# A change to a kernel

A Trainium2 kernel in raw Bass. Each change is traced through the code before it is run; then its result is given, and at the end why.

## The inputs

From the reference program:

~~~python
D_MODEL = 2048
BATCH = 1
SEQ = 256
DEPTH = 1
CHUNK = 64
RET_WIDTH = D_MODEL // 2
RET_HEADS = 8
RET_HEAD_DIM = RET_WIDTH // RET_HEADS
SSM_WIDTH = D_MODEL - RET_WIDTH
SSM_GROUP = 16
SSM_GROUPS = SSM_WIDTH // SSM_GROUP
SSM_STATE = 64
D_FF = -(-8 * D_MODEL // (3 * 256)) * 256
IN_WIDTH = 4 * RET_WIDTH + SSM_WIDTH
ROPE_BASE = 10000.0
EPS = 1e-6
kernel_name = "hybrid_retention_s5_block"
_drawn_inputs = setup_inputs
def setup_inputs(seed: int = 0) -> dict:
    key = jax.random.key(seed)
    ks = jax.random.split(key, 24)
    f32 = jnp.float32
    L = DEPTH
    def nrm(k, shape, scale):
        return jax.random.normal(k, shape, f32) * scale
    def gain(k, shape):
        return 1.0 + 0.02 * jax.random.normal(k, shape, f32)
    n = jnp.arange(SSM_STATE, dtype=f32)
    return {
        "x": nrm(ks[0], (BATCH, SEQ, D_MODEL), 1.0),
        "norm_mix_g": gain(ks[1], (L, D_MODEL)),
        "w_in": nrm(ks[2], (L, D_MODEL, IN_WIDTH), D_MODEL ** -0.5),
        "ret_gn_g": gain(ks[3], (L, RET_WIDTH)),
        "ssm_a_re": -0.5 + 0.01 * nrm(ks[4], (L, SSM_GROUPS, SSM_STATE), 1.0),
        "ssm_a_im": math.pi * n + 0.01 * nrm(ks[5], (L, SSM_GROUPS, SSM_STATE), 1.0),
        "ssm_log_dt": jax.random.uniform(ks[6], (L, SSM_GROUPS), f32, math.log(1e-3), math.log(1e-1)),
        "ssm_b_re": nrm(ks[7], (L, SSM_GROUPS, SSM_STATE, SSM_GROUP), (2 * SSM_GROUP) ** -0.5),
        "ssm_b_im": nrm(ks[8], (L, SSM_GROUPS, SSM_STATE, SSM_GROUP), (2 * SSM_GROUP) ** -0.5),
        "ssm_c_re": nrm(ks[9], (L, SSM_GROUPS, SSM_GROUP, SSM_STATE), (2 * SSM_STATE) ** -0.5),
        "ssm_c_im": nrm(ks[10], (L, SSM_GROUPS, SSM_GROUP, SSM_STATE), (2 * SSM_STATE) ** -0.5),
        "ssm_d": nrm(ks[11], (L, SSM_WIDTH), 1.0),
        "ssm_w_glu": nrm(ks[12], (L, SSM_WIDTH, SSM_WIDTH), SSM_WIDTH ** -0.5),
        "ssm_b_glu": nrm(ks[13], (L, SSM_WIDTH), 0.01),
        "ssm_out_g": gain(ks[14], (L, SSM_WIDTH)),
        "w_out": nrm(ks[15], (L, D_MODEL, D_MODEL), D_MODEL ** -0.5),
        "norm_ffn_g": gain(ks[16], (L, D_MODEL)),
        "w_gate": nrm(ks[17], (L, D_MODEL, D_FF), D_MODEL ** -0.5),
        "w_up": nrm(ks[18], (L, D_MODEL, D_FF), D_MODEL ** -0.5),
        "w_down": nrm(ks[19], (L, D_FF, D_MODEL), D_FF ** -0.5),
        "norm_final_g": gain(ks[20], (D_MODEL,)),
    }
def setup_inputs(seed=0):
    import zlib
    import numpy as np
    out = dict(_drawn_inputs(seed))
    spreads = {}
    factors = {'norm_mix_g': 2.801,
     'ret_gn_g': 54.652,
     'ssm_a_re': 200.0,
     'ssm_b_glu': 45.616,
     'ssm_out_g': 100.96,
     'norm_ffn_g': 18.974,
     'norm_final_g': 23.685,
     'ssm_a_im': 44.008,
     'ssm_log_dt': 45.848,
     'ssm_b_re': 61.48,
     'ssm_b_im': 60.192,
     'ssm_c_re': 60.696,
     'ssm_c_im': 61.384}
    for name, (base, spread) in spreads.items():
        noise = np.random.default_rng([zlib.crc32(name.encode()), seed]).standard_normal(out[name].shape)
        drawn = base * np.exp(spread * noise) if base else spread * noise
        out[name] = __import__('jax').numpy.asarray(drawn.astype(out[name].dtype))
    for name, factor in factors.items():
        out[name] = (out[name] * factor).astype(out[name].dtype)
    return out
~~~

## The kernel

This version passes the check below. Parts that the changes do not touch are left out, as marked.

~~~python
from contextlib import ExitStack
import numpy as np
import concourse.bass as bass
from concourse import mybir
P = 128
D_MODEL = 2048
SEQ = 256
TOK = SEQ // P
CHUNK = 64
HEADS = 8
HEAD_DIM = 128
RET_W = D_MODEL // 2
GROUPS, STATE, CH = 64, 64, 16
# ... lines 14 to 18 left out
LOC, NCH = 8, 32
KPAD = 2 * LOC - 1
RAW = 4
SPL = 4
CK = 2 * NCOL
GRP = KB // 2
# ... lines 25 to 40 left out
V_MIX, V_FFN, V_BGLU, V_OUTG, V_RETG, V_SGN, V_TURN, V_COUNT = 0, 16, 32, 40, 48, 56, 58, 59
N_VEC = V_COUNT + 32
BG = 8
NB = GROUPS // BG
HALF = GROUPS // 2
HB = NB // 2
CBUF, TBUF = 3, 2
PARAM_AT = 9
# ... lines 49 to 77 stand in the diff
SIDE_FIRST = (GLU0 + 3, GLU0 + 4)
SIDE_FIRST_LOW = (GLU0 + 4,)
WARM = 4
def build(nc, A, out):
    ctx = ExitStack()
    def sb(name, shape, dt=F32):
        return ctx.enter_context(nc.sbuf_tensor(name, shape, dt))
    def overlay(*layers):
        made, size = {}, 0
        for layer in layers:
            with ExitStack() as scope:
                for name, shape, dt in layer:
                    made[name] = scope.enter_context(nc.sbuf_tensor(name, shape, dt))
                size = max(size, sum(4 * int(np.prod(s[1:])) for _, s, _ in layer))
        sb("room_" + layers[0][0][0], [P, size // 4])
        return made
    def sem(name):
        return ctx.enter_context(nc.semaphore(name))
    with ctx:
        raw = sb("raw", [P, RAW, CK])
        w_hi = sb("w_hi", [P, SPL, CK], F32R)
        w_lo = sb("w_lo", [P, SPL, CK], F32R)
        actA_hi = sb("actA_hi", [P, 8, SEQ], F32R)
        actA_lo = sb("actA_lo", [P, 8, SEQ], F32R)
        m = overlay(
# ... lines 103 to 106 left out
        m = overlay([("x2", [P, TOK, D_MODEL], F32)],
                    [("state", [P, GROUPS, NCH], F32), ("swapped", [P, GROUPS, NCH], F32)],
                    [("below_kT", [P, GROUPS, NCH], F32), ("kT", [P, HEADS, SEQ], F32)],
                    [("warm", [P, NCOL], F32)])
        x2, state, swapped, kT, warm = (m[k] for k in ("x2", "state", "swapped", "kT", "warm"))
        m = overlay([("qT", [P, HEADS, SEQ], F32)], [("u_tok", [P, TOK, 1024], F32)],
                    [("cosA", [P, HALF, NCH], F32), ("sinA", [P, HALF, NCH], F32)])
        qT, u_tok, cosA, sinA = m["qT"], m["u_tok"], m["cosA"], m["sinA"]
        ret = qT
        m = overlay([("u_loc", [P, GROUPS, NCH], F32)],
                    [("ffE_hi", [P, 4, SEQ], F32R), ("ffE_lo", [P, 4, SEQ], F32R)])
        u_loc, ffE_hi, ffE_lo = (m[k] for k in ("u_loc", "ffE_hi", "ffE_lo"))
        m = overlay(
            [("v", [P, TOK, RET_W], F32), ("sg", [P, TOK, RET_W], F32)],
            [("below_uT", [P, TOK, RET_W], F32), ("uT", [P, 8, SEQ], F32)],
            [("below_cosB", [P, TOK, RET_W], F32), ("cosB", [P, HALF, NCH], F32), ("sinB", [P, HALF, NCH], F32)],
            [("below_y1", [P, TOK, RET_W], F32), ("y1", [P, 2, LOC, HB, 2, CH], F32)],
# ... lines 124 to 126 left out
        v, sg, uT, x_tok, g_final = (m[k] for k in ("v", "sg", "uT", "x_tok", "g_final"))
        cos, sin, y1 = (cosA, m["cosB"]), (sinA, m["sinB"]), m["y1"]
        m = overlay(
            [("b_im", [P, GROUPS, CH], F32), ("above_b_im", [P, 2, GROUPS, CH], F32), ("b_re", [P, GROUPS + 1, CH], F32),
             ("c", [P, 2, GROUPS, CH], F32), ("pr", [P, LOC + 1, GROUPS], F32), ("pi", [P, LOC + 1, GROUPS], F32)],
# ... lines 132 to 137 left out
        sb("to_128", [P, 16])
        m = overlay(
            [("cl", [P, CBUF, BG, LOC + 1, CH], F32), ("k_tab", [P, TBUF, BG, P], F32),
             ("decays", [P, HALF, NCH], F32)],
            [("below_wb_t", [P, BG, LOC + 1, CH], F32), ("wb_t", [P, BG, LOC, CH], F32), ("above_wb_t", [P, P], F32),
             ("wb0", [P, BG, LOC, CH], F32), ("below_wb1", [P, P], F32),
             ("wb1", [P, BG, LOC, CH], F32), ("wb2", [P, BG, LOC, CH], F32)],
# ... lines 145 to 154 left out
        m = overlay(
            [("wbT", [P, 2, BG, P], F32)],
            [("dec", [P, 2, TOK, SEQ], F32), ("sT", [P, 2, TOK, SEQ], F32)],
        )
        wbT, dec, sT = (m[k] for k in ("wbT", "dec", "sT"))
        cl_t = sb("cl_t", [P, BG, LOC + 1, CH])
        kst = sb("kst", [P, 2, 2, KPAD * CH])
        vec = sb("vec", [P, N_VEC])
        ident = sb("ident", [P, P])
        ones = sb("ones", [P, 1])
        par = sb("par", [P, 3, GROUPS])
# ... lines 166 to 172 stand in the diff
        ss = sb("ss", [P, 5, TOK])
        ss4 = sb("ss4", [P, 2, 4, TOK])
        rstd = sb("rstd", [P, 5, TOK])
        bn = sb("bn", [P, 2 * HEADS, 6])
        mv = sb("mv", [P, 2 * HEADS, 2])
        rv = sb("rv", [P, 2 * HEADS])
        rret = sb("rret", [P, 2 * HEADS])
        ps = ctx.enter_context(nc.psum_tensor("ps", [P, 8, NCOL], F32))
        R_MIX, R_SSM, R_FFN, R_FIN = range(4)
        u_dram = nc.dram_tensor("u_scratch", (RET_W, SEQ), F32, kind="Internal").ap()
        k_dram = nc.dram_tensor("k_scratch", (NB, 2, P, KPAD * CH), F32, kind="Internal").ap()
# ... lines 184 to 186 left out
        d_u = [sem(f"d_u{i}") for i in range(2)]
        d_xtok = [sem(f"d_xtok{i}") for i in range(TOK)]
        d_b, d_c = sem("d_b"), sem("d_c")
        d_swap = [sem(f"d_swap{i}") for i in range(2)]
        d_swap_back = [sem(f"d_swap_back{i}") for i in range(2)]
        d_dec = [sem(f"d_dec{i}") for i in range(2)]
        d_ktab = [sem(f"d_ktab{i}") for i in range(TBUF)]
        d_kst = [sem(f"d_kst{i}") for i in range(2)]
        d_vec, d_par, d_rope, d_dsk, d_ident, d_xres, d_gfin, d_out = (sem(n) for n in (
            "d_vec", "d_par", "d_rope", "d_dsk", "d_ident", "d_xres", "d_gfin", "d_out"))
        names = (
            "high_done low_done pe_done xh_ready xl_ready proj_free dve_step pool_step angles_ready turn_step decays_ready scanned state_ready "
# ... lines 199 to 205 stand in the diff
        S = {n: sem(n) for n in names}
        block = ctx.enter_context(nc.Block())
        def in_col(n):
            return IN_COLS[n // GRP]
        def chunk_source(n):
            if n < GLU0:
                c, k = in_col(n), 2 * (n % GRP)
# ... lines 213 to 227 left out
        def h2(kb, part):
            if kb < 8:
                return (actA_hi, actA_lo)[part][:, kb, :]
            return (h2B_hi, h2B_lo)[part][:, kb - 8, :]
        def act_block(kb, part):
            if kb < 8:
                return (actA_hi, actA_lo)[part][:, kb, :]
            return (actB_hi, actB_lo)[part][:, kb - 8, :]
        def wide(x, k):
            return x[:, k].unsqueeze(2).to_broadcast([P, GROUPS, CH])
        def s5_group(b):
            return slice(BG * b, BG * (b + 1))
# ... lines 240 to 248 left out
        def _(sp):
            def load(n, src, turn=None):
                slot = n % RAW
                if turn is not None:
                    sp.wait_ge(S["low_done"], turn * TURN + (n - RAW + 1))
                elif n >= RAW:
                    sp.wait_ge(S["low_done"], n - RAW + 1)
                glu = turn is None and GLU0 <= n < RET0
                sp.dma_start((raw4 if glu else raw2)[:, slot], src).then_inc(d_raw[slot], 16)
            def load_decay(h):
                if h < 2:
                    sp.wait_ge(S["v_mm"], NB)
                else:
                    sp.wait_ge(S["sT_ready"], h - 1)
                sp.dma_start(dec[:, h % 2], A["decay"][h]).then_inc(d_dec[h % 2], 16)
            def before(n):
                if n < KB // 2:
                    sp.dma_start(xT[:, 2 * n:2 * n + 2], A["xT"][:, 2 * n:2 * n + 2]).then_inc(d_xT[n], 16)
                for t in range(TOK):
                    if n == 6 + 2 * t:
                        sp.dma_start(x_tok[:, t], A["x_tok"][:, t]).then_inc(d_xtok[t], 16)
                if n == 9:
                    sp.dma_start(ident[:], A["ident"]).then_inc(d_ident, 16)
                if n == 10:
                    sp.dma_start(b_re[:, 0:GROUPS], A["bc"][:, 0]).then_inc(d_b, 16)
                    sp.dma_start(b_im[:], A["bc"][:, 1]).then_inc(d_b, 16)
                if n == 13:
                    sp.dma_start(c_tab[:], A["bc"][:, 2:4]).then_inc(d_c, 16)
# ... lines 277 to 283 stand in the diff
                        load_decay(h)
                if n == GLU0 + 9:
                    sp.wait_ge(S["y1T_mm"], 4)
                    sp.wait_ge(S["score_mm"], HEADS)
                    sp.dma_start(x2[:], A["x_tok"]).then_inc(d_xres, 16)
            for n in range(LOOP0):
                before(n)
                load(n, chunk_source(n))
            sp.wait_ge(S["ret_ready"], 2)
            sp.dma_start(g_final[:], A["g_final"]).then_inc(d_gfin, 16)
            with sp.Fori(0, FG - 1) as j:
# ... lines 295 to 308 left out
            for i in range(3):
                t, h = divmod(i, 2)
                sp.wait_ge(S["fin_ready"], i + 1)
                sp.dma_start(out[:, t, 1024 * h:1024 * (h + 1)], x_gain[:, t, 1024 * h:1024 * (h + 1)]
                             ).then_inc(d_out, 16)
            sp.wait_ge(d_out, 64)
        @block.scalar
        def _(act):
            def high(n, turn=None, at=None):
# ... lines 318 to 326 left out
                nc.scalar.activation(w_hi[:, s % SPL], raw[:, s % RAW], ACT.Copy).then_inc(S["high_done"], 1)
            def xh(r):
# ... lines 329 to 331 left out
                for kb in (2 * r, 2 * r + 1):
                    nc.scalar.activation(act_block(kb, 0), xT[:, kb], ACT.Copy, scale=vec[:, V_MIX + kb:V_MIX + kb + 1]
# ... lines 334 to 337 left out
            nc.scalar.activation(half[:, 0:1], warm[:, 0:1], ACT.Copy).then_inc(S["table_ready"], 1)
            def ret_out(p):
                act.wait_ge(S["head_mm"], 2 * p + 2)
                nc.scalar.activation(ret[:, 2 * p:2 * p + 2].rearrange("p h s -> p (h s)"), ps[:, 7],
                                     ACT.Copy).then_inc(S["out_free"], 1)
# ... lines 343 to 354 left out
            def qk_evac(i):
# ... lines 356 to 359 left out
                nc.scalar.activation(dst.rearrange("p (a b) s -> p a (b s)", a=2), ps[:, 4:6], ACT.Copy
                                     ).then_inc(S["qk_free"], 1)
            def side(n):
# ... lines 363 to 368 left out
                    nc.scalar.activation(ps[:, 4:8], x_tok[:, t].rearrange("p (a b) -> p a b", a=4), ACT.Square,
                                         accum_out=ss[:, R_MIX, t:t + 1]).then_inc(S["ss_ready"], 1)
                if n == 16:
                    act.wait_ge(d_c, 16)
                    for x, scale in ((0, vec[:, V_SGN + 1:V_SGN + 2]), (1, -1.0)):
                        c_flat = c_tab[:, x].rearrange("p g c -> p (g c)")
                        nc.scalar.activation(c_flat, c_flat, ACT.Copy, scale=scale).then_inc(S["c_ready"], 1)
                if n == 8:
# ... lines 377 to 383 stand in the diff
                    if gi == 0:
                        act.wait_ge(S["rstd_mix_ready"], 1)
                    act.wait_ge(S["pe_done"], GRP * (gi + 1))
                    for t in range(TOK):
                        src = ps[:, 2 * (gi % 2) + t]
                        scale = rstd[:, R_MIX, t:t + 1]
                        half_ = (c % 2) * NCOL
                        if c >= 8:
                            dst, func = u_tok[:, t, half_:half_ + NCOL], ACT.Copy
                        elif c >= 6:
                            dst, func = sg[:, t, half_:half_ + NCOL], ACT.Silu
                        elif c >= 4:
                            dst, func = v[:, t, half_:half_ + NCOL], ACT.Copy
                        else:
                            dst, func = qs[:, t], ACT.Copy
                            if gi == 4 and t == 0:
                                act.wait_ge(S["wb_ready"], NB)
                            if t == 0 and gi > 4:
                                act.wait_ge(S["qr_ready"], gi - 4)
                        if gi == 8 and t == 0:
                            act.wait_ge(S["y1T_mm"], 4)
                        nc.scalar.activation(dst, src, func, scale=scale).then_inc(S["proj_free"], 1)
                for h in range(2):
                    if n == U_TR[h] + 4:
                        act.wait_ge(S["uT_mm"], h + 1)
                        nc.scalar.activation(uT[:, 4 * h:4 * h + 4].rearrange("p (a b) s -> p a (b s)", a=2),
                                             ps[:, 4:6], ACT.Copy).then_inc(S["u_copied"], 1)
                for b in range(NB):
                    if n == WB_AT[b]:
                        if b == 0:
                            act.wait_ge(d_b, 32)
                        if b >= 3:
                            act.wait_ge(S["wb_mm"], b - 2)
                        nc.scalar.activation(wb[b % 3][:, :, 0], b_re[:, s5_group(b)], ACT.Copy
                                             ).then_inc(S["wb0_ready"], 1)
                    if n == TR_AT[b] + 4:
                        act.wait_ge(S["wb_mm"], b + 1)
                        if b >= 2:
# ... lines 422 to 434 stand in the diff
                            act.wait_ge(S["const_ready"], 1)
                        if b >= 2:
                            act.wait_ge(d_kst[b % 2], 16 * (b // 2))
                        nc.scalar.activation(kst_w[:, b % 2, :, LOC - 1:], ps[:, 6, 0:2 * P]
                                             .rearrange("p (h d c) -> p h d c", h=2, c=CH), ACT.Copy
                                             ).then_inc(S["kpsum_free"], 1)
                    if n == Y_AT[b] + 4:
                        act.wait_ge(S["y_mm"], b + 1)
                        if b == 0:
                            act.wait_ge(S["state_ready"], 2)
                        nc.scalar.activation(y1[:, b // HB, :, b % HB].rearrange("p j a c -> p a j c"),
                                             ps[:, Y_BANK[b], 0:2 * P].rearrange("p (a j c) -> p a j c", a=2, j=LOC),
                                             ACT.Gelu_apprx_tanh).then_inc(S["y1_ready"], 1)
                for h in range(2):
                    if n == TURN_AT[h]:
                        turn_tables(h)
                    if n == DECAYS_AT[h]:
# ... lines 452 to 456 left out
                        nc.scalar.activation(decays[:, :, 1:], scr[:, 0, HALF * h:HALF * (h + 1)].unsqueeze(2)
                                             .to_broadcast([P, HALF, NCH - 1]), ACT.Copy
                                             ).then_inc(S["decays_ready"], 1)
                for i in range(4):
                    if n == QK_TR[i] + 4:
                        qk_evac(i)
                    if n == HEAD_AT[2 * i + 1] + 4:
                        ret_out(i)
                    if n == Y1T_OUT[i]:
                        y1T_out(i)
                for h in range(2):
                    if n == Y1T_AT[h]:
                        act.wait_ge(S["y1T_ready"], 2 * h + 2)
                        act.wait_ge(S["y_mm"], NB)
                        nc.scalar.activation(y1T_parts[h][0][:], y1T[:, 4 * h:4 * h + 4], ACT.Copy
                                             ).then_inc(S["y1T_hi_ready"], 1)
# ... lines 473 to 483 left out
            def y1T_out(r):
                h, part = divmod(r, 2)
                act.wait_ge(S["y1T_mm"], r + 1)
                if r == 0:
                    act.wait_ge(S["cl_ready"], NB)
                dst = y1T[:, 4 * h:4 * h + 4].rearrange("p q (j k) -> p j q k", j=LOC)
                nc.scalar.activation(dst[:, 4 * part:4 * part + 4].rearrange("p j q k -> p q j k"),
                                     ps[:, (7, 6)[h]].rearrange("p (j q k) -> p q j k", j=4, q=4), ACT.Copy
                                     ).then_inc(S["y1T_ready"], 1)
            def glu_pair(p):
                act.wait_ge(S["pe_done"], GLU0 + GLU_END[p])
                for j in range(2):
                    c8 = 2 * p + j
                    nc.scalar.activation(zT[:, c8], ps[:, 2 * (p % 2) + j, 0:SEQ], ACT.Sigmoid,
                                         bias=vec[:, V_BGLU + c8:V_BGLU + c8 + 1]).then_inc(S["sig_ready"], 1)
            def glu_half(q):
# ... lines 500 to 502 left out
                for c in range(4):
                    c8 = 4 * q + c
                    nc.scalar.activation(actB_hi[:, c8], zT[:, c8], ACT.Copy,
                                         scale=vec[:, V_OUTG + c8:V_OUTG + c8 + 1]).then_inc(S["ssm_hi"], 1)
            def ret_high(q):
                for p in (2 * q, 2 * q + 1):
                    act.wait_ge(S["retT_mm"], p + 1)
                    for h in range(2):
                        nc.scalar.activation(actA_hi[:, 2 * p + h], ps[:, 4 + p, SEQ * h:SEQ * (h + 1)], ACT.Copy,
                                             scale=vec[:, V_RETG + 2 * p + h:V_RETG + 2 * p + h + 1]
                                             ).then_inc(S["ret_hi"], 1)
            def h2_high(c):
                act.wait_ge(S["h2_mm"], c + 1)
                for k in range(4):
                    kb = 4 * c + k
                    src = ps[:, 4 + 2 * (c % 2) + k // 2, SEQ * (k % 2):SEQ * (k % 2 + 1)]
                    nc.scalar.activation(h2(kb, 0), src, ACT.Copy, scale=vec[:, V_FFN + kb:V_FFN + kb + 1]
# ... lines 520 to 542 left out
            def ffT_high(count):
                act.wait_ge(S["ffT_mm"], count)
                nc.scalar.activation(ffT_hi[:].rearrange("p (a b) s -> p a (b s)", a=2), ps[:, 4:6], ACT.Copy
# ... lines 546 to 550 left out
            def turn(j, last=False):
                for c in range(SPL, TURN + SPL):
# ... lines 553 to 556 left out
                    if last and c == 2 * GRP + 8:
                        act.wait_ge(S["ffT_mm"], FG)
                        nc.scalar.activation(ffE_hi[:].rearrange("p (a b) s -> p a (b s)", a=2), ps[:, 0:2], ACT.Copy
# ... lines 560 to 575 left out
            nc.scalar.activation(x_gain[:, 1, 1024:2048], x_gain[:, 1, 1024:2048], ACT.Copy, scale=rstd[:, R_FIN, 1:2]
# ... lines 577 to 580 left out
        def _(dve):
            steps = [0]
            def link(ins):
                steps[0] += 1
                ins.then_inc(S["dve_step"], 1)
# ... lines 586 to 613 left out
            def angles():
# ... lines 615 to 623 left out
                link(ts(scr[:, 11], scr[:, 10], LOC / (2 * np.pi), None, ALU.mult))
# ... lines 625 to 658 left out
            def s5_powers(done):
# ... lines 660 to 663 left out
                tr = cl_t[:].rearrange("p g d c -> p (g d c)")[:, 0:4 * GROUPS].rearrange("p (a g) -> p a g", a=4)
                ti = cl_t[:].rearrange("p g d c -> p (g d c)")[:, 4 * GROUPS:8 * GROUPS].rearrange(
                    "p (a g) -> p a g", a=4)
                complex_mul(pr[:, done + 1:2 * done + 1], pi[:, done + 1:2 * done + 1],
                            pr[:, 1:done + 1], pi[:, 1:done + 1], times(pr, done, done), times(pi, done, done),
                            tr[:, 0:done], ti[:, 0:done])
# ... lines 670 to 674 left out
            def of_groups(x, b, n):
                return x[:, s5_group(b)].unsqueeze(2).to_broadcast([P, BG, n, CH])
            def of_powers(x, b, first, n):
                return x[:, first:first + n, s5_group(b)].rearrange("p d g -> p g d").unsqueeze(3).to_broadcast(
                    [P, BG, n, CH])
            def wb_table(b):
# ... lines 681 to 687 left out
                tt(o, of_groups(b_re, b, LOC - 1), of_powers(pr, b, 1, LOC - 1), ALU.mult)
                link(tt(t, of_groups(b_im, b, LOC - 1), of_powers(pi, b, 1, LOC - 1), ALU.mult))
                tt(o, o, t, ALU.add).then_inc(S["wb_ready"], 1)
            def input_factors():
                p_r, p_i = pr[:], pi[:]
                t = cl_t[:].rearrange("p g d c -> p (g d c)").rearrange("p (x d g) -> p x d g", x=2, g=GROUPS)
                def every(x):
                    return scr[:, x].unsqueeze(1).to_broadcast([P, LOC + 1, GROUPS])
# ... lines 696 to 701 left out
            def angle_table(h):
# ... lines 703 to 707 left out
                link(tt(c[:], scr[:, 2, HALF * h:HALF * (h + 1)].unsqueeze(2).to_broadcast([P, HALF, NCH]),
                        vec[:, V_COUNT:V_COUNT + NCH].unsqueeze(1).to_broadcast([P, HALF, NCH]), ALU.mult))
                link(ts(flat(s[:]), flat(c[:]), MAGIC, None, ALU.add))
                stt(flat(c[:]), flat(s[:]), -MAGIC, flat(c[:]), ALU.add, ALU.subtract).then_inc(S["angles_ready"], 1)
            def scan_states(h):
                dve.wait_ge(d_swap[h], 32)
# ... lines 714 to 731 left out
            def cl_table(b):
# ... lines 733 to 737 left out
                if b == 2:
                    dve.wait_ge(S["wb_mm"], NB)
                if b >= CBUF:
                    dve.wait_ge(S["y_mm"], b - CBUF + 1)
                tt(o, of_groups(c_tab[:, 0], b, LOC + 1), of_powers(pr, b, 0, LOC + 1), ALU.mult)
                link(tt(cl_t[:], of_groups(c_tab[:, 1], b, LOC + 1), of_powers(pi, b, 0, LOC + 1), ALU.mult))
                tt(o, o, cl_t[:], ALU.add).then_inc(S["cl_ready"], 1)
            def rotate(i):
                if i == 0:
                    dve.wait_ge(d_rope, 16)
                dve.wait_ge(S["proj_free"], 2 * (4 + i) + 2)
                if i:
                    dve.wait_ge(S["qk_mm"], i)
                four = [P, 4, HEAD_DIM]
                x = [qs[:, t].rearrange("p (h d) -> p h d", h=4) for t in range(TOK)]
                y = [qr[:, t].rearrange("p (h d) -> p h d", h=4) for t in range(TOK)]
                for t in range(TOK):
                    last = tt(y[t], x[t], rope[:, t, 0].unsqueeze(1).to_broadcast(four), ALU.mult)
                for t in range(TOK):
                    for a in range(2):
                        lo_, hi_ = slice(64 * a, 64 * a + 64), slice(64 * (1 - a), 64 * (1 - a) + 64)
                        last = tt(rot[:, t].rearrange("p (h d) -> p h d", h=4)[:, :, lo_], x[t][:, :, hi_],
                                  rope[:, t, 1, lo_].unsqueeze(1).to_broadcast([P, 4, 64]), ALU.mult)
# ... lines 761 to 769 left out
            def head_stats(p):
                dve.wait_ge(S["out_free"], p + 1)
                last = None
                for k in range(4 * p, 4 * p + 4):
                    last = nc.vector.bn_stats(bn[:, k], ret[:, k // 2, P * (k % 2):P * (k % 2 + 1)])
                link(last)
                for k in range(4 * p, 4 * p + 4):
                    last = nc.vector.bn_aggr(mv[:, k], bn[:, k])
                if p % 2:
                    last.then_inc(S["bn_ready"], 1)
            def normalise(q):
                dve.wait_ge(S["rret_ready"], q + 1)
                for h in range(4 * q, 4 * q + 4):
                    for t in range(TOK):
                        g = sg[:, t, P * h:P * (h + 1)]
                        last = ts(g, g, rret[:, 2 * h + t:2 * h + t + 1], None, ALU.mult)
                link(last)
                for h in range(4 * q, 4 * q + 4):
                    for t in range(TOK):
                        o = ret[:, h, P * t:P * (t + 1)]
                        last = stt(o, o, mv[:, 2 * h + t, 0:1], sg[:, t, P * h:P * (h + 1)], ALU.subtract, ALU.mult)
                last.then_inc(S["ret_ready"], 1)
            def y1_low(q):
                dve.wait_ge(S["y1T_hi_ready"], q + 1)
                hi, lo = y1T_parts[q]
                tt(lo[:], y1T[:, 4 * q:4 * q + 4], hi[:].bitcast(F32), ALU.subtract).then_inc(S["y1T_lo_ready"], 1)
            def glu_half(q):
                dve.wait_ge(S["sig_ready"], 4 * q + 4)
# ... lines 798 to 803 left out
            def ret_low(q):
                for p in (2 * q, 2 * q + 1):
                    dve.wait_ge(S["ret_hi"], 2 * p + 2)
                    for h in range(2):
                        gain_low(actA_lo[:, 2 * p + h], ps[:, 4 + p, SEQ * h:SEQ * (h + 1)], V_RETG + 2 * p + h,
                                 actA_hi[:, 2 * p + h]).then_inc(S["ret_lo"], 1)
# ... lines 810 to 849 left out
            def side(n):
# ... lines 851 to 860 left out
                for h in range(2):
                    if n == ANGLE_AT[h]:
                        angle_table(h)
                    if n == SCAN_AT[h]:
                        scan_states(h)
                    if n == BACK_AT[h]:
# ... lines 867 to 869 left out
                for b in range(NB):
                    if n == WB_AT[b]:
                        wb_table(b)
                    if n == CL_AT[b]:
                        cl_table(b)
                    if n == K_AT[b] + 4:
                        dve.wait_ge(S["kpsum_free"], b + 1)
                        diag = kst_w[:, b % 2, :, LOC - 1]
# ... lines 878 to 887 left out
                for q in range(2):
                    if n == Y1T_AT[q]:
                        y1_low(q)
                    if n == NORM_AT[q]:
# ... lines 892 to 969 left out
        def _(pool):
            steps = [0]
            def link(ins):
                steps[0] += 1
                ins.then_inc(S["pool_step"], 1)
# ... lines 975 to 982 left out
            nc.gpsimd.memset(kst_w[:, 0, :, 0:LOC - 1], 0.0)
            nc.gpsimd.memset(kst_w[:, 1, :, 0:LOC - 1], 0.0).then_inc(S["const_ready"], 1)
# ... lines 985 to 994 left out
            nc.gpsimd.memset(state[:, :, 0], 0.0).then_inc(S["zero_ready"], 1)
            def u_local(h):
# ... lines 997 to 1001 left out
                for i in range(LOC):
                    pool.dma_start(u_loc[i * CH:(i + 1) * CH, groups],
                                   u_dram.rearrange("(g c) (i k) -> i c g k", c=CH, k=NCH)[LOC - 1 - i, :, groups]
                                   ).then_inc(d_u[h], 16)
            def swap(h, signal):
                x, y = state_half(h)
                for a in range(2):
                    pool.dma_start(y[STATE * a:STATE * (a + 1)], x[STATE * (1 - a):STATE * (2 - a)]
                                   ).then_inc(signal[h], 16)
# ... lines 1011 to 1013 left out
            def load_k(b):
                pool.wait_ge(d_kst[b % 2], 16 * (b // 2 + 1))
                if b == 0:
                    pool.wait_ge(S["wb_mm"], NB)
                if b >= TBUF:
                    pool.wait_ge(S["y_mm"], b - TBUF + 1)
                for i in range(LOC):
                    pool.dma_start(k_tab[i * CH:(i + 1) * CH, b % TBUF],
                                   k_dram[b].rearrange("h (q r) w -> r (h q) w", r=2 * CH)[0:CH, :, i * CH:i * CH + P]
                                   ).then_inc(d_ktab[b % TBUF], 16)
            for h in range(2):
                u_local(h)
            pool.wait_ge(S["v_free"], HB)
# ... lines 1027 to 1040 stand in the diff
            for q in range(2):
                if q == 0:
                    for b in range(6, NB):
                        store_k(b)
                        load_k(b)
                pool.wait_ge(S["bn_ready"], q + 1)
                at = slice(8 * q, 8 * q + 8)
                link(ts(rv[:, at], mv[:, at, 1], 1.0, EPS, ALU.mult, ALU.add))
                rsqrt(rret[:, at], rv[:, at], S["rret_ready"], 8)
# ... lines 1050 to 1066 left out
        def _(pe):
            mm, tr = nc.tensor.matmul, nc.tensor.transpose
            def three(o, x_hi, x_lo, h, l, first, last):
                mm(o, x_hi, h, start=first, stop=False)
                mm(o, x_hi, l, start=False, stop=False)
                return mm(o, x_lo, h, start=False, stop=last)
            def column_chunk(n, s, blocks, banks, first, last):
                for k in range(2):
                    at = slice(NCOL * k, NCOL * (k + 1))
                    hi, lo = blocks[k]
                    for t in range(TOK):
                        tok = slice(P * t, P * (t + 1))
                        ins = three(ps[:, banks + t], hi[:, tok], lo[:, tok], w_hi[:, s, at], w_lo[:, s, at],
                                    first and k == 0, last and k == 1)
                        if 2 * k + t == 3:
                            ins.then_inc(S["pe_done"], 1)
# ... lines 1083 to 1092 left out
            def u_transposes(h):
                pe.wait_ge(S["proj_free"], 2 * h + 2)
# ... lines 1095 to 1097 left out
                else:
                    pe.wait_ge(S["wbT_ready"], sum(t < U_TR[1] for t in TR_AT))
                for blk in range(4 * h, 4 * h + 4):
                    for t in range(TOK):
                        at = (blk % 2) * SEQ + t * P
                        ins = tr(ps[:, 4 + blk // 2 % 2, at:at + P], u_tok[:, t, P * blk:P * (blk + 1)], ident[:])
                ins.then_inc(S["uT_mm"], 1)
            def wb_transposes(b, part):
                if part == 1:
# ... lines 1107 to 1109 left out
                    if b:
                        pe.wait_ge(S["wbT_ready"], b)
                for g in range(4 * (part - 1), 4 * part):
                    ins = tr(ps[:, 4 + g // 4, P * (g % 4):P * (g % 4 + 1)],
                             wb[b % 3][:, g].rearrange("p d c -> p (d c)"), ident[:])
                if part == 2:
                    ins.then_inc(S["wb_mm"], 1)
            def k_tables(b):
                pe.wait_ge(S["cl_ready"], b + 1)
                if b == 0:
                    pe.wait_ge(S["b_pad_ready"], 1)
                else:
                    pe.wait_ge(S["kpsum_free"], b)
                for g in range(BG):
                    h, q = divmod(g, 4)
                    gg = BG * b + g
                    ins = mm(ps[32 * q:32 * q + 32, 6, P * h:P * (h + 1)],
# ... lines 1127 to 1144 stand in the diff
                    pe.wait_ge(S["wbT_ready"], NB)
                else:
                    pe.wait_ge(S["qk_free"], i)
                if i == 2:
                    pe.wait_ge(S["sT_ready"], 4)
                for h in range(4):
                    for t in range(TOK):
                        at = (h % 2) * SEQ + t * P
                        ins = tr(ps[:, 4 + h // 2, at:at + P], qr[:, t, P * h:P * (h + 1)], ident[:])
                ins.then_inc(S["qk_mm"], 1)
            def score(h):
# ... lines 1156 to 1159 left out
                for a in range(TOK):
                    ins = mm(ps[:, 4 + h % 2, SEQ * a:SEQ * (a + 1)], kT[:, h, P * a:P * (a + 1)], qT[:, h],
                             start=True, stop=True)
                ins.then_inc(S["score_mm"], 1)
            def head(h):
                pe.wait_ge(S["sT_ready"], h + 1)
                if h == 0:
                    pe.wait_ge(S["proj_free"], 8)
                    pe.wait_ge(S["y1_ready"], sum(bank == 7 for bank in Y_BANK))
                elif h % 2 == 0:
                    pe.wait_ge(S["out_free"], h // 2)
                    if h == 4:
                        pe.wait_ge(S["y1T_ready"], 2)
                for t in range(TOK):
                    at = (h % 2) * SEQ + t * P
                    for a in range(TOK):
                        ins = mm(ps[:, 7, at:at + P], sT[:, h % 2, a, P * t:P * (t + 1)],
                                 v[:, a, P * h:P * (h + 1)], start=(a == 0), stop=(a == TOK - 1))
                ins.then_inc(S["head_mm"], 1)
            def y_batch(b):
                pe.wait_ge(S["state_ready"], b // HB + 1)
                pe.wait_ge(d_ktab[b % TBUF], 16 * LOC * (b // TBUF + 1))
                if b:
                    pe.wait_ge(S["y1_ready"], b)
                else:
                    pe.wait_ge(S["v_free"], NB)
                if Y_BANK[b] == 6:
                    pe.wait_ge(S["kpsum_free"], NB)
                for a in range(2):
                    at = slice(P * a, P * (a + 1))
                    for q in range(4):
                        mm(ps[32 * q:32 * q + 32, Y_BANK[b], at], u_loc[:, BG * b + 4 * a + q],
                           k_tab[:, b % TBUF, 4 * a + q], start=True, stop=False)
                    for q in range(4):
                        ins = mm(ps[32 * q:32 * q + 32, Y_BANK[b], at], state[:, BG * b + 4 * a + q],
                                 cl[:, b % CBUF, 4 * a + q, 1:].rearrange("p d c -> p (d c)"),
                                 start=False, stop=True)
                ins.then_inc(S["y_mm"], 1)
            def y1_transposes(r):
                h, part = divmod(r, 2)
                pe.wait_ge(S["y1_ready"], HB * (h + 1))
                if r == 0:
                    pe.wait_ge(S["out_free"], 2)
                if part:
                    pe.wait_ge(S["y1T_ready"], r)
                for i in range(4):
                    ins = tr(ps[:, (7, 6)[h], P * i:P * (i + 1)],
                             y1[:, h, 4 * part + i].rearrange("p b a c -> p (b a c)"), ident[:])
                ins.then_inc(S["y1T_mm"], 1)
            def ret_transposes(q):
                pe.wait_ge(S["ret_ready"], q + 1)
                if q:
                    pe.wait_ge(S["y1T_ready"], 4)
# ... lines 1213 to 1215 left out
                for p in (2 * q, 2 * q + 1):
                    for h in range(2):
                        for t in range(TOK):
                            at = SEQ * h + P * t
                            ins = tr(ps[:, 4 + p, at:at + P], ret[:, 2 * p + h, P * t:P * (t + 1)], ident[:])
                    ins.then_inc(S["retT_mm"], 1)
            def channel_squares(part):
                if part == 0:
                    pe.wait_ge(S["const_ready"], 1)
                    pe.wait_ge(S["sqT_ready"], 2)
                    pe.wait_ge(S["ret_lo"], 4)
                t, half_ = divmod(part, 2)
                for k in range(4 * half_, 4 * half_ + 4):
                    ins = mm(ps[:, 4, t:t + 1], sqT[:, k, P * t:P * (t + 1)], ones[:], start=(k == 0), stop=(k == 7))
                if part == 3:
                    ins.then_inc(S["ssq_mm"], 1)
            def h2_transposes(c):
# ... lines 1233 to 1237 left out
                for k in range(4):
                    for t in range(TOK):
                        at = (k % 2) * SEQ + t * P
                        col = P * (4 * c + k)
                        ins = tr(ps[:, 4 + 2 * (c % 2) + k // 2, at:at + P], x2[:, t, col:col + P], ident[:])
                ins.then_inc(S["h2_mm"], 1)
            def ff_transposes(count, bank=4):
                pe.wait_ge(S["ff_ready"], count)
                for k in range(4):
                    for t in range(TOK):
                        at = (k % 2) * SEQ + t * P
                        ins = tr(ps[:, bank + k // 2, at:at + P], ff_act[:, t, P * k:P * (k + 1)], ident[:])
                ins.then_inc(S["ffT_mm"], 1)
            def beside(n, part):
# ... lines 1252 to 1263 stand in the diff
                for h in range(2):
                    if n == U_TR[h]:
                        u_transposes(h)
                for i in range(4):
                    if n == QK_TR[i]:
                        qk_transposes(i)
                for h in range(HEADS):
                    if n == HEAD_AT[h]:
# ... lines 1272 to 1274 left out
                for r in range(4):
                    if n == Y1T_MM[r]:
# ... lines 1277 to 1284 left out
            for _ in range(WARM):
                mm(ps[:, 7], warm[:, 0:P], warm[:], start=True, stop=True)
            for n in range(N_IN):
# ... lines 1288 to 1290 left out
                if i == 0 and gi >= 2:
                    pe.wait_ge(S["proj_free"], 2 * gi - 2)
# ... lines 1293 to 1295 left out
            for n in range(GLU0, RET0):
                pair, half_ = GLU_ORDER[n - GLU0]
                if half_ == 0:
                    if pair < 2:
                        pe.wait_ge(S["proj_free"], 18 + 2 * pair)
                    else:
                        pe.wait_ge(S["sig_ready"], 2 * (pair - 1))
                pe.wait_ge(S["y1T_lo_ready"], 1 + half_)
                ready(n)
                for k in range(4):
                    hi, lo = (x[:, k] for x in y1T_parts[half_])
                    for j in range(2):
# ... lines 1308 to 1310 left out
                        mm(o, w_hi[:, n % SPL, at], hi, start=first, stop=False)
                        mm(o, w_hi[:, n % SPL, at], lo, start=False, stop=False)
                        ins = mm(o, w_lo[:, n % SPL, at], hi, start=False, stop=last)
                ins.then_inc(S["pe_done"], 1)
                side(n)
            for n in range(RET0, FFN0):
                idx, i = divmod(n - RET0, 4)
                c, part = idx % 4, idx // 4
                if i == 0 and idx >= 2:
                    pe.wait_ge(S["cols_added"], idx - 1)
                if part == 0 and i == 0 and c < 2:
                    pe.wait_ge(S["sig_ready"], 6 + 2 * c)
                if part == 0 and c == 0:
                    pe.wait_ge(S["ret_lo"], 2 * i + 2)
                if part == 1 and c == 0 and i == 0:
                    pe.wait_ge(S["ssm_lo"], 8)
                ready(n)
                column_chunk(n, n % SPL, act_pair(8 * part + 2 * i), 2 * (c % 2), i == 0, i == 3)
# ... lines 1329 to 1340 left out
            def turn(j, final=False):
                for c in range(TURN):
                    part, i = divmod(c, GRP)
# ... lines 1344 to 1350 left out
                    if part < 2:
                        column_chunk(None, c % SPL, h2_pair(2 * i), 2 * part, i == 0, i == GRP - 1)
# ... lines 1353 to 1377 left out
            for t in range(TOK):
                tok = slice(P * t, P * (t + 1))
                for k in range(4):
                    s, at = (GRP - 2 + k // 2) % SPL, slice(NCOL * (k % 2), NCOL * (k % 2 + 1))
                    ins = three(ps[:, 4 + t], ffE_hi[:, k, tok], ffE_lo[:, k, tok], w_hi[:, s, at], w_lo[:, s, at],
                                k == 0, k == 3)
                ins.then_inc(S["last_mm"], 1)
SSM_ORDER = np.arange(RET_W).reshape(2, 8, 4, CH).transpose(0, 2, 1, 3).reshape(-1)
def _time_order():
    return (LOC * np.arange(NCH)[None, :] + np.arange(LOC)[:, None]).reshape(-1)
def _constants():
# ... lines 1389 to 1395 left out
    decay = np.where(seen, np.exp(log_g[:, None, None] * dist), 0.0) * HEAD_DIM ** -0.5
    decay = decay.reshape(HEADS, TOK, P, SEQ).transpose(0, 2, 1, 3)
    hd = HEAD_DIM // 2
    freqs = f32(10000.0) ** (-np.arange(hd, dtype=f32) / f32(hd))
    ang = (time.astype(f32)[:, None] * freqs[None, :]).astype(np.float64)
    rope = np.stack([np.concatenate([np.cos(ang)] * 2, 1), np.concatenate([-np.sin(ang), np.sin(ang)], 1)], 1)
    rope = rope.reshape(TOK, P, 2, HEAD_DIM).transpose(1, 0, 2, 3)
# ... lines 1403 to 1406 left out
    return [np.ascontiguousarray(a, dtype=f32) for a in (decay, rope, eye16, np.eye(P), sign)]
def kernel(**inputs):
# ... lines 1409 to 1411 left out
    decay, rope, eye16, ident, sign = _constants()
    x = a["x"][0].reshape(NCH, LOC, D_MODEL).transpose(1, 0, 2).reshape(SEQ, D_MODEL)
# ... lines 1414 to 1423 left out
    arrays = {
        "xT": x.T.reshape(KB, P, SEQ).transpose(1, 0, 2),
        "x_tok": x.reshape(TOK, P, D_MODEL).transpose(1, 0, 2),
        "vec": np.concatenate([cols("norm_mix_g"), cols("norm_ffn_g"), cols("ssm_b_glu"), cols("ssm_out_g"),
                               cols("ret_gn_g"), sign, -sign, -6.283185 * sign,
                               np.broadcast_to(np.arange(NCH, dtype=np.float32), (P, NCH))], 1),
# ... lines 1430 to 1435 left out
        "decay": decay, "rope": rope, "eye16": eye16, "ident": ident,
# ... lines 1437 to 1446 left out
    y = r.results[0]["out"].transpose(1, 0, 2).reshape(LOC, NCH, D_MODEL).transpose(1, 0, 2)
    return np.ascontiguousarray(y).reshape(1, SEQ, D_MODEL)
~~~

## The check

Each version is built for the chip and then run in the instruction-level simulator with its race detector on. The run must end, and the outputs must be finite and agree with the reference within bounds. A version can fail by a data race, a semaphore race, a deadlock, NaN or inf, wrong values, a read of memory that it has not written, or a refusal by the build. The simulator fills memory that was never written with NaN and refuses most reads of bytes that still belong to an earlier tile. The race detector takes semaphore waits and drains, with what follows from them, as order. Queue order serves between TensorE's matmuls and transposes, except in the row-tile case below; on another engine it does not order a compute instruction's write after an earlier compute instruction's read, whatever the distance. It also counts as data races, when nothing orders them, two engines on one PSUM bank and 32-partition quadrant, reads included; two matmuls from different row tiles of one tiling mode into one bank and quadrant; and two Pool instructions in which different Q7 cores both read or both write the same 16 partitions, the cores being counted from each operand's start partition. A wait on an engine's compute instruction covers its earlier compute instructions. Most reads of SBUF or PSUM bytes last written under another tensor's name are refused, padding included.

## Change 1, to the kernel above

~~~diff
--- before.py
+++ after.py
@@ -49,29 +49,30 @@
 U_TR = (12, 19)
 WB_AT = (13, 15, 18, 20, 22, 24, 26, 28)
 TR_AT = (15, 17, 21, 23, 25, 27, 29, 31)
-V_AT = (21, 22, 24, 26, 28, 30, 32, 34)
+V_AT = (21, 23, 25, 27, 29, 31, 33, 35)
+LAST_V_AT = V_AT[-1] + 2
 ANGLE_AT = (23, 27)
 TURN_AT = (26, 30)
-DECAYS_AT = (28, 36)
+DECAYS_AT = (28, 38)
 FACTOR_AT = 29
-SCAN_AT = (31, 39)
-BACK_AT = (35, 43)
-CL_AT = (29, 31, 34, 43, 46, 48, 55, 59)
-K_AT = (31, 34, 37, 45, 48, 50, 57, 61)
-Y_AT = (41, 44, 46, 53, 56, 58, 65, 69)
+SCAN_AT = (33, 42)
+BACK_AT = (37, 45)
+CL_AT = (29, 31, 34, 44, 47, 50, 56, 60)
+K_AT = (31, 34, 37, 46, 49, 52, 58, 62)
+Y_AT = (42, 45, 47, 54, 57, 60, 66, 70)
 Y_BANK = (7, 7, 7, 7, 7, 7, 6, 6)
 QK_AT = tuple(GRP * (gi + 1) + 3 for gi in (4, 5, 6, 7))
 QK_TR = (45, 53, 65, 69)
 SCORE_AT = (58, 58, 61, 62, 72, 72, 75, 76)
 DECAY_AT = (62, 62, 65, 66, 76, 76, 79, 80)
 DECAY_LOAD = (55, 55, 65, 66, 70, 71, 80, 81)
-HEAD_AT = (61, 62, 65, 66, 75, 76, 78, 79)
+HEAD_AT = (62, 63, 65, 66, 75, 76, 78, 79)
 STATS_AT = (67, 71, 81, 83)
 NORM_AT = (79, 85)
 RET_TR = (83, 85)
-SG_DUE = 4 + GRP - 1 + 8 * GRP + 4
-Y1T_MM = (70, 72, 73, 75)
-Y1T_OUT = (74, 76, 77, 79)
+SG_DUE = 4 + GRP - 1 + 8 * GRP + 5
+Y1T_MM = (70, 72, 74, 76)
+Y1T_OUT = (74, 76, 78, 80)
 Y1T_AT = (79, 84)
 GLU_ORDER = ((0, 0), (1, 0), (0, 1), (1, 1), (2, 0), (2, 1), (3, 0), (3, 1))
 GLU_END = (3, 4, 6, 8)
@@ -166,7 +167,8 @@
         dsk = sb("dsk", [P, GROUPS // 4])
         eye16 = sb("eye16", [P, CH])
         dtmp = sb("dtmp", [P, GROUPS // 4, CH])
-        rope = sb("rope", [P, TOK, 2, HEAD_DIM])
+        m = overlay([("rope", [P, TOK, 2, HEAD_DIM], F32)], [("vt", [P, 2, P], F32)])
+        rope, vt = m["rope"], m["vt"]
         scr = sb("scr", [P, 14, GROUPS])
         e_tile = sb("e_tile", [P, GROUPS])[:]
         half = sb("half", [P, 2 * HEADS])
@@ -199,7 +201,7 @@
             "const_ready warm_ready table_ready c_ready ss_ready rstd_mix_ready rstd_ssm_ready rstd_ffn_ready rstd_fin_ready dt_ready trig_in_ready "
             "trig_ready pow_ready uT_mm u_copied cl_ready wb_ready wb0_ready wb_mm k_mm wbT_ready "
             "kpsum_free kst_ready r8_ready b_pad_ready v_mm v_free qr_ready qk_mm qk_free score_mm sT_ready head_mm out_free "
-            "bn_ready rret_ready ret_ready retT_mm ret_hi ret_lo y_mm y1_ready zero_ready y1T_mm y1T_ready y1T_hi_ready y1T_lo_ready sig_ready "
+            "bn_ready rret_ready ret_ready retT_mm ret_hi ret_lo y_mm y1_ready zero_ready vt_ready vT_mm y1T_mm y1T_ready y1T_hi_ready y1T_lo_ready sig_ready "
             "zT_ready sqT_ready ssm_hi ssm_lo ssq_mm ssq_ready cols_added last_added h2_mm h2_hi h2_lo x2_sq silu_ready ff_ready "
             "ffT_mm ffT_hi_ready ffT_lo_ready fin_sq gain_done fin_ready fin1_ready last_mm"
         ).split()
@@ -277,7 +279,8 @@
                 if n == 14:
                     sp.dma_start(dsk[:], A["dsk"]).then_inc(d_dsk, 16)
                     sp.dma_start(eye16[:], A["eye16"]).then_inc(d_dsk, 16)
-                if n == 20:
+                if n == LAST_V_AT + 4:
+                    sp.wait_ge(S["vT_mm"], NB)
                     sp.dma_start(rope[:], A["rope"]).then_inc(d_rope, 16)
                 for h in range(HEADS):
                     if n == DECAY_LOAD[h]:
@@ -377,7 +380,7 @@
                     act.wait_ge(S["trig_in_ready"], 1)
                     nc.scalar.activation(scr[:, 6], scr[:, 4], ACT.Sin).then_inc(S["trig_ready"], 1)
                     nc.scalar.activation(scr[:, 7], scr[:, 4], ACT.Sin, scale=0.5).then_inc(S["trig_ready"], 1)
-                evac = (n - 4 - (GRP - 1)) // GRP if r == 0 and n != SG_DUE - 4 else 8 if n == SG_DUE else -1
+                evac = (n - 4 - (GRP - 1)) // GRP if r == 0 and n != SG_DUE - 5 else 8 if n == SG_DUE else -1
                 if 0 <= evac < len(IN_COLS):
                     gi = evac
                     c = IN_COLS[gi]
@@ -422,13 +425,19 @@
                             act.wait_ge(S["v_mm"], b - 1)
                         nc.scalar.activation(wbT[:, b % 2].rearrange("p (a g) s -> p a (g s)", a=2), ps[:, 4:6],
                                              ACT.Copy).then_inc(S["wbT_ready"], 1)
-                    if n == V_AT[b] + 4:
-                        act.wait_ge(S["v_mm"], b + 1)
+                    if n == (V_AT + (LAST_V_AT,))[b + 1] + 4:
+                        act.wait_ge(S["vT_mm"], b + 1)
                         if b == 0:
                             act.wait_ge(S["zero_ready"], 1)
                         nc.scalar.activation(state[:, s5_group(b), 1:],
-                                             ps[:, 7, 0:NCH * BG].rearrange("p (g k) -> p g k", g=BG)[:, :, 0:NCH - 1],
+                                             ps[:, 7, 2 * P:4 * P].rearrange("p (g k) -> p g k", g=BG)[:, :, 0:NCH - 1],
                                              ACT.Copy).then_inc(S["v_free"], 1)
+                    if n == V_AT[b] + 4:
+                        act.wait_ge(S["v_mm"], b + 1)
+                        if b:
+                            act.wait_ge(S["vT_mm"], b)
+                        nc.scalar.activation(vt[:], ps[:, 7, 0:2 * P].rearrange("p (a s) -> p a s", a=2), ACT.Copy
+                                             ).then_inc(S["vt_ready"], 1)
                     if n == K_AT[b] + 4:
                         act.wait_ge(S["k_mm"], b + 1)
                         if b == 0:
@@ -1027,14 +1036,14 @@
             swap(0, d_swap)
             pool.wait_ge(S["scanned"], 1)
             swap(0, d_swap_back)
-            pool.wait_ge(S["v_free"], NB)
-            swap(1, d_swap)
             store_k(0)
             load_k(0)
             store_k(1)
+            pool.wait_ge(S["v_free"], NB)
+            swap(1, d_swap)
+            load_k(1)
             pool.wait_ge(S["scanned"], 2)
             swap(1, d_swap_back)
-            load_k(1)
             for b in range(2, 6):
                 store_k(b)
                 load_k(b)
@@ -1127,18 +1136,24 @@
                              b_re[:, gg:gg + 2].rearrange("p a c -> p (a c)"),
                              cl[:, b % CBUF, g, 0:LOC].rearrange("p d c -> p (d c)"), start=True, stop=True)
                 ins.then_inc(S["k_mm"], 1)
-            def chunk_inputs(b, part):
-                if part == 0:
-                    pe.wait_ge(S["wbT_ready"], b + 1)
-                    if b % HB == 0:
-                        pe.wait_ge(d_u[b // HB], 16 * LOC)
-                    if b:
-                        pe.wait_ge(S["v_free"], b)
-                for g in (2 * part, 2 * part + 1):
-                    ins = mm(ps[:, 7, NCH * g:NCH * (g + 1)], wbT[:, b % 2, g], u_loc[:, BG * b + g],
-                             start=True, stop=True)
-                if part == 3:
-                    ins.then_inc(S["v_mm"], 1)
+            def inputs_back(b):
+                pe.wait_ge(S["vt_ready"], b + 1)
+                for a in range(2):
+                    ins = tr(ps[:, 7, P * (2 + a):P * (3 + a)], vt[:, a], ident[:])
+                ins.then_inc(S["vT_mm"], 1)
+            def chunk_inputs(b):
+                pe.wait_ge(S["wbT_ready"], b + 1)
+                if b % HB == 0:
+                    pe.wait_ge(d_u[b // HB], 16 * LOC)
+                if b >= 2:
+                    pe.wait_ge(S["v_free"], b - 1)
+                if b:
+                    inputs_back(b - 1)
+                for a in range(2):
+                    for q in range(4):
+                        ins = mm(ps[32 * q:32 * q + 32, 7, P * a:P * (a + 1)], u_loc[:, BG * b + 4 * a + q],
+                                 wbT[:, b % 2, 4 * a + q], start=True, stop=True)
+                ins.then_inc(S["v_mm"], 1)
             def qk_transposes(i):
                 pe.wait_ge(S["qr_ready"], i + 1)
                 if i == 0:
@@ -1252,12 +1267,14 @@
                 for b in range(NB):
                     if n == TR_AT[b] and part in (1, 2):
                         wb_transposes(b, part)
-                    if n == V_AT[b]:
-                        chunk_inputs(b, part)
+                    if n == V_AT[b] and part == 0:
+                        chunk_inputs(b)
                     if n == K_AT[b] and part == 0:
                         k_tables(b)
                     if n == Y_AT[b] and part == 0:
                         y_batch(b)
+                if n == LAST_V_AT and part == 0:
+                    inputs_back(NB - 1)
                 if n == RET0 + 6:
                     channel_squares(part)
             def side(n):
~~~

### Trace

1. Hunks in order.
 - Schedule: `V_AT` becomes 21,23,...,35 with `LAST_V_AT`=37. `DECAYS_AT`, `SCAN_AT`, `BACK_AT`, `CL_AT`, `K_AT`, `Y_AT`, `HEAD_AT`, `SG_DUE`, `Y1T_MM` and `Y1T_OUT` move.
 - Buffers: `rope` shares bytes with a new `vt` [P,2,P].
 - Semaphores: `vt_ready` and `vT_mm` are added.
 - SP: the rope load moves from n=20 to n=41 behind `vT_mm`>=8.
 - ACT: the skip test becomes `SG_DUE - 5`; state evacuation reads bank 7 columns 256:512 after `vT_mm`; a new copy goes from bank 7 columns 0:256 to `vt`.
 - Pool: `v_free`>=NB and `swap(1)` move below `store_k(1)`; `load_k(1)` moves above `scanned`>=2.
 - PE: `chunk_inputs` swaps its operands and writes four column tiles; `inputs_back` transposes; `beside` calls both at part 0.

2. Layout. `mm(ps[32*q:32*q+32, 7, P*a:...], u_loc[:, BG*b+4*a+q], wbT[:, b % 2, 4*a+q])` has K=128, M=32 and N=128, so row 32q+k holds state s of group 4a+q at chunk k. The transpose of `vt[:, a]` puts s on partitions and column 256+128a+32q+k. The read `"p (g k) -> p g k", g=BG` over 256 columns gives g=4a+q, as before. All operands are fp32, M=32 starts at a quadrant, and one bank is used. The values agree.

3. Accumulate bits. Every matmul has `start=True, stop=True`. `first_mm` clears a bank × quadrant's bits but not its data, and no partial sum is open in bank 7. K=128 uses all rows, so no two row tiles meet. Closed.

4. Handshake, b=0, 1, 2.
 - PE 21: `wbT_ready`>=1 and `d_u[0]`, then matmuls, `v_mm`=1. ACT 25 waits for 1 and writes `vt`; `vt_ready`=1.
 - PE 23: `wbT_ready`>=2, then `inputs_back(0)` waits `vt_ready`>=1; `vT_mm`=1; matmuls; `v_mm`=2. PE 23 needs ACT 25, which needs PE only through chunk 21.
 - ACT 27: iteration b=0 waits `vT_mm`>=1 and writes state, `v_free`=1; iteration b=1 waits `v_mm`>=2 and `vT_mm`>=1 and overwrites `vt`.
 - PE 25: `v_free`>=1, `vt_ready`>=2. The transposes then overwrite columns that ACT has finished reading.
 Last: PE 35 gives `v_mm`=8; ACT 39 gives `vt_ready`=8; PE 37 gives `vT_mm`=8; ACT 41 gives `v_free`=8. No cycle.

5. Bank 7 suspicion. ACT 27 reads state after `vT_mm`>=1 only, while PE 23 issues eight more matmuls into bank 7 right after those transposes. Can ACT read while PE writes? The PSUM page of the Trainium skill makes that a collision even at different columns. ACT's reuse of `w_hi[:, n % SPL]` for n=27 requires chunk 23 to have been consumed, which is `pe_done`>=24. In `column_chunk`, `pe_done` rises at `2 * k + t == 3`, the last group of the chunk, and `chunk_inputs` runs at part 0, inside the chunk if `beside` is called per group. The wait inside `high` and the loop order are left out. `SIDE_FIRST = (GLU0 + 3, GLU0 + 4)` names 83 and 84 as exceptions, which indicates that elsewhere `high(n)` precedes `side(n)`. Then `pe_done` covers the matmuls before the state read. The `vt` read waits for `v_mm` itself. This is the narrowest spot.

6. Bank 7 afterwards. `y_batch(0)` waits `v_free`>=NB=8, so ACT's last read is over. `k_tables` uses bank 6. At the start, `wbT_ready`>=1 orders PE after ACT's earlier squares into banks 4 to 7.

7. `rope` and `vt`. All `vt` reads finish by `vT_mm`=8, and the rope DMA waits for that; ACT's `vt` writes precede those transposes. `rotate(0)` waits `d_rope`>=16, and the DMA writes every rope byte under its own name. Can SP's wait at n=41 starve the chain? Loads through 40 are already issued, PE 37 needs ACT 39, and neither needs raw 41. ACT 41 gets raw 41 once PE 37 is done. Closed.

8. Other operands. wbT slot b%2: the evacuation for b=7 at ACT 35 waits `v_mm`>=6, from PE 31; PE 35 then waits `wbT_ready`>=8. Decay loads over `wbT` still wait `v_mm`>=NB.

9. Pool order. `swap(0)` needs `v_free`>=4, now ACT 33; DVE's scan at 33 waits on it, and ACT 33 needs only chunk 29. At ACT 41, iteration b=2 waits `d_kst[0]`>=16 before iteration b=7 raises `v_free` to 8. Had Pool still waited for `v_free`=8 before `store_k(0)`, that would be circular; now `store_k(0)` and `store_k(1)` come first, and they need K work at 35 and 38. Moving `load_k(1)` up adds only `d_kst[1]`, from `store_k(1)`. `swap(1)` then serves the scan at DVE 42.

10. State chain. DVE 44 (`cl_table(3)`) waits `y_mm`>=1 from PE 42, which needs `state_ready`>=1 (about DVE 37), `d_ktab[0]` and `v_free`=8 (ACT 41). ACT 46 waits `state_ready`>=2, from the return step at DVE 45, whose `swap_back(1)` follows `scanned`=2. No edge returns from DVE 45 to ACT 46.

11. K and Y middle trips. cl(5) at DVE 50 needs y(2), PE 47, which needs `y1_ready`>=2 at ACT 49 and `load_k(2)`. cl(6) at 56 needs y(3), PE 54, which needs `load_k(3)` after K(3)+4=50. cl(7) at 60 needs y(4), PE 57, after K(4)+4=53. y(6) at PE 66 needs `kpsum_free`=8 from ACT 66, reachable once chunk 62 is done.

12. Tail. IN_WIDTH 5120 gives ten column groups, so GLU0=80. `SG_DUE`=4+7+64+5=80; the skip is at 75, as before. Evacuation 8 at ACT 80 waits `y1T_mm`>=4 from PE 76, and PE 80's `proj_free`>=18 needs ACT 80. r=1 at PE 72 needs ACT 74; r=2 at 74 needs y(7)'s evacuation at ACT 74; r=3 at 76 needs ACT 78. Head 0 at 62 waits `y1_ready`>=6 from ACT 64, needing chunk 60. Head 4 at 75 needs `y1T_ready`>=2, ACT 76. Head 6 at 78 needs `out_free`>=3, ACT 80, after chunk 76. All advance.

13. Weighing. No wrong value, unwritten read or cycle was found; SBUF does not grow, because `vt` (1 KiB) fits under `rope` (2 KiB). The riskiest access is ACT's state read of bank 7 while the next batch's matmuls write it; the closing fact is the `w_hi` slot reuse through `pe_done`, with its wait line unseen. The forecast is a pass, with a PSUM race as the alternative.

Verdict before the run: it passes the check (chance of passing: 80 in 100).

### Result

The version read memory that it had not written, or went out of bounds.

~~~text
RuntimeError: Attempt to read data for sbuf tensor sg (id: 34) accessed memory that's potentially conflicting with
  - y1 (line 91, 
~~~

## Trying a fix

The message, cut after "line 91, ", says that a read under the name `sg` (id 34) touched bytes that still belong to `y1`; line 91 goes with `y1`. The overlay puts both 8 KiB above `v`, so evacuation 8 must write `sg` before `normalise(0)` reads it. `normalise` waits only for `rret_ready`. Before the change, ACT 79 ran evacuation 8 and then the copy that raises `y1T_hi_ready`; `y1_low(0)` at DVE 79 waits for that copy just before `normalise(0)`. Setting `SG_DUE` to 80 puts evacuation 8 one trip behind it, and `NORM_AT[0]` stayed 79. The repair must order the read after `proj_free` reaches 18. A wait inside `normalise` does so whatever the schedule, and 20 covers `q=1`.

~~~diff
--- before.py
+++ after.py
@@ -789,4 +789,5 @@
             def normalise(q):
                 dve.wait_ge(S["rret_ready"], q + 1)
+                dve.wait_ge(S["proj_free"], 18 + 2 * q)
                 for h in range(4 * q, 4 * q + 4):
                     for t in range(TOK):
~~~

Each evacuation raises `proj_free` twice, so 18 covers evacuation 8 and 20 covers evacuation 9. The new risk is a cycle, because DVE 79 now waits for ACT 80. ACT 80 needs PE 76 and, likely, raw 80, which SP loads after `low_done` 77; none of these needs DVE 79. `ret_out(2)` and `head(6)` come after that evacuation or off its path. A pass is likelier; a bank 7 race hidden so far is the alternative. Chance of passing: 80 in 100.

The patched version passed the check.

The run confirms that ordering `normalise` after `proj_free` clears the refused read and that no cycle follows; the patched version was not run on a chip. The patch cures the fault and keeps the new schedule. DVE's trip 79 now waits for ACT's trip 80. The value 20 repeats an order that `y1_low(1)` already gave. That `NORM_AT` calls `normalise`, and that evacuations 8 and 9 fill the halves of `sg` in that order, rests on left-out lines.

## Why change 1 failed

The rule comes from the check: most reads of bytes last written under another tensor's name are refused, and `normalise`'s read of `sg` is one of them. Before the change `sg` was protected only indirectly. ACT's queue put evacuation 8 before the copy that raises `y1T_hi_ready`, and a wait on an engine's compute instruction covers its earlier compute instructions.

A chip could go wrong too: engines order only through semaphores, so DVE could scale old `y1` values (not run).

The trace in hindsight. Step 12 was incomplete. It wrote "Evacuation 8 at ACT 80 waits `y1T_mm`>=4 from PE 76, and PE 80's `proj_free`>=18 needs ACT 80", which checks who releases the moved write and PE's wait, but not who reads its result. DVE's `normalise` was visited by no step, and step 13's statement that no unwritten read was found rested on that gap, so its forecast of a pass was false.

The printed code was enough to raise the question, although `IN_COLS` and the line under `if n == NORM_AT[q]:` are left out: `g = sg[:, t, P * h:P * (h + 1)]`, `NORM_AT[0]`=79, a single wait on `rret_ready`, and in ACT's `side` the evacuation block standing above the `Y1T_AT` block. Comparing 79 with the new 80 raises it.

Step 13 ranked the bank 7 state read as the main risk. The patched version makes no edit there and ran clean in the simulator.

To carry over. When a change delays a write, list every reader of those bytes and what orders each after the write. An order borrowed from a later instruction on the writer's queue vanishes once the write moves past it.
